# A change to a kernel

A Trainium2 kernel in raw Bass. Each change is traced through the code before it is run; then its result is given, and at the end why.

## The inputs

From the reference program:

~~~python
D_MODEL = 1024
BATCH = 1
SEQ = 256
DEPTH = 2
CHUNK = 64
N_MIXERS = 2
POOL_WINDOWS = (2, 4, 8, 16)
N_POOL_GROUPS = len(POOL_WINDOWS)
POOL_GROUP_DIM = D_MODEL // N_POOL_GROUPS
HEAD_DIM = 64
N_HEADS = D_MODEL // HEAD_DIM
Q_BLOCK = 128
D_FF_DENSE = ((8 * D_MODEL // 3 + 127) // 128) * 128
N_EXPERTS = 8
TOP_K = 2
D_FF_EXPERT = 7 * D_MODEL // 2
RMS_EPS = 1e-6
N_POOL_LAYERS = (DEPTH + 1) // 2
N_ATTN_LAYERS = DEPTH // 2
N_DENSE_LAYERS = (DEPTH + 1) // 2
N_MOE_LAYERS = DEPTH // 2
NEG_INF = -1e30
kernel_name = "hybrid_pool_fox_moe_trunk"
_drawn_inputs = setup_inputs
def setup_inputs(seed: int = 0) -> dict:
    key = jax.random.key(seed)
    ks = jax.random.split(key, 16)
    D, H = D_MODEL, N_HEADS
    def nrm(k, shape, fan_in):
        return jax.random.normal(k, shape, jnp.float32) * (fan_in ** -0.5)
    x = jax.random.normal(ks[0], (BATCH, SEQ, D), jnp.float32)
    norm_g = 1.0 + 0.05 * jax.random.normal(ks[1], (DEPTH, 4, D), jnp.float32)
    pool_w = nrm(ks[2], (N_POOL_LAYERS, N_POOL_GROUPS, POOL_GROUP_DIM, POOL_GROUP_DIM), POOL_GROUP_DIM)
    pool_scale = 1.0 + 0.1 * jax.random.normal(ks[3], (N_POOL_LAYERS, D), jnp.float32)
    attn_w_in = nrm(ks[4], (N_ATTN_LAYERS, D, 3 * D + H), D)
    attn_b_f = 3.0 + 0.5 * jax.random.normal(ks[5], (N_ATTN_LAYERS, H), jnp.float32)
    attn_w_out = nrm(ks[6], (N_ATTN_LAYERS, D, D), D)
    ffn_w_gate = nrm(ks[7], (N_DENSE_LAYERS, D, D_FF_DENSE), D)
    ffn_w_up = nrm(ks[8], (N_DENSE_LAYERS, D, D_FF_DENSE), D)
    ffn_w_down = nrm(ks[9], (N_DENSE_LAYERS, D_FF_DENSE, D), D_FF_DENSE)
    moe_w_router = nrm(ks[10], (N_MOE_LAYERS, D, N_EXPERTS), D)
    moe_w_gate = nrm(ks[11], (N_MOE_LAYERS, N_EXPERTS, D, D_FF_EXPERT), D)
    moe_w_up = nrm(ks[12], (N_MOE_LAYERS, N_EXPERTS, D, D_FF_EXPERT), D)
    moe_w_down = nrm(ks[13], (N_MOE_LAYERS, N_EXPERTS, D_FF_EXPERT, D), D_FF_EXPERT)
    return {"x": x, "norm_g": norm_g, "pool_w": pool_w, "pool_scale": pool_scale,
            "attn_w_in": attn_w_in, "attn_b_f": attn_b_f, "attn_w_out": attn_w_out,
            "ffn_w_gate": ffn_w_gate, "ffn_w_up": ffn_w_up, "ffn_w_down": ffn_w_down,
            "moe_w_router": moe_w_router, "moe_w_gate": moe_w_gate,
            "moe_w_up": moe_w_up, "moe_w_down": moe_w_down}
def setup_inputs(seed=0):
    import zlib
    import numpy as np
    out = dict(_drawn_inputs(seed))
    spreads = {}
    factors = {}
    for name, (base, spread) in spreads.items():
        noise = np.random.default_rng([zlib.crc32(name.encode()), seed]).standard_normal(out[name].shape)
        drawn = base * np.exp(spread * noise) if base else spread * noise
        out[name] = __import__('jax').numpy.asarray(drawn.astype(out[name].dtype))
    for name, factor in factors.items():
        out[name] = (out[name] * factor).astype(out[name].dtype)
    return out
~~~

## The kernel

This version passes the check below. Parts that the changes do not touch are left out, as marked.

~~~python
from contextlib import ExitStack
import numpy as np
import concourse.bass as bass
from concourse import mybir
P = 128
D = 1024
KB = D // P
T = 256
TB = T // P
HALF = 512
POOL_WINDOWS = (2, 4, 8, 16)
POOL_G = len(POOL_WINDOWS)
H = 16
HD = D // H
F_DENSE = 2816
FG = 256
N_FG = F_DENSE // FG
E = 8
F_EXP = 3584
N_EG = F_EXP // HALF
EPS = 1e-6
NEG_INF = -1e30
UNIT = 2048
RAW_SLOTS = 7
SPLIT_SLOTS = 3
FFN_U0 = 1
V_U0 = FFN_U0 + 3 * N_FG
QK_U0 = V_U0 + 4
OUT_U0 = QK_U0 + H // 2
MOE_U0 = OUT_U0 + 4
ROUND_UNITS = 6 * N_EG
SELECT_STEPS = 10
X_ROUNDS = 3
C_IDENT = 0
C_TRI = 128
C_ONES = 256
C_TRIS = 384
C_MASK = 512
C_IOTA = 896
C_ALL = 1024
WARM_START = 30
WARM = (40, 30, 10, 20)
def select(eng, ops, chain, before, gpos, gpos_next, slots_step, gate, sel, sel2, gsel, consts, ready,
           ready_count, done, ALU):
    iota = consts[:, C_IOTA:C_IOTA + P]
    ops.tensor_tensor(gpos_next[:, :, :], gpos[:, :, :], slots_step[:, :, :], ALU.subtract).then_inc(chain, 1)
    n = 1
    for tb in range(TB):
        for i, to in enumerate((sel, sel2)):
            ops.tensor_scalar(to[:, tb, :], iota, gpos[:, tb, i:i + 1], None, ALU.is_equal).then_inc(chain, 1)
            n += 1
    eng.wait_ge(chain, before + n)
    for tb in range(TB):
        ops.tensor_tensor(gsel[:, tb, :], sel[:, tb, :], gate[:, tb, 0:1].to_broadcast([P, P]),
                          ALU.mult).then_inc(chain, 1)
        n += 1
    eng.wait_ge(chain, before + n)
    ops.tensor_tensor(sel[:, :, :], sel[:, :, :], sel2[:, :, :], ALU.add).then_inc(ready, 1)
    eng.wait_ge(ready, ready_count)
    for tb in range(TB):
        ops.tensor_tensor(sel2[:, tb, :], sel2[:, tb, :], gate[:, tb, 1:2].to_broadcast([P, P]),
                          ALU.mult).then_inc(chain, 1)
        n += 1
    eng.wait_ge(chain, before + n)
    ops.tensor_tensor(gsel[:, :, :], gsel[:, :, :], sel2[:, :, :], ALU.add).then_inc(chain, 1)
    n += 1
    ops.tensor_scalar(gpos[:, :, :], gpos_next[:, :, :], 0.0, None, ALU.add).then_inc(done, 1)
    return n
def trunk(nc, x_d, norm_g, pool_w, pool_scale, w_in, b_f, w_out, ffn_gate, ffn_up, ffn_down,
# ... lines 70 to 74 left out
    ALU = mybir.AluOpType
    ACT = mybir.ActivationFunctionType
    AX = mybir.AxisListType
    with ExitStack() as ctx:
        def sb(name, shape, dt=f32):
            return ctx.enter_context(nc.sbuf_tensor(name, shape, dt))
        def sem(name):
            return ctx.enter_context(nc.semaphore(name))
# ... lines 83 to 86 left out
        xn = sb("xn", [P, TB, D])
        h_hi = sb("h_hi", [P, KB, T], f32r)
        h_lo = sb("h_lo", [P, KB, T], f32r)
        with nc.sbuf_tensor("o_hi", [P, KB, T], f32r) as o_hi:
            pass
        y = sb("y", [P, TB, D])
        gain = sb("gain", [P, 2, D])
        consts = sb("consts", [P, C_ALL])
        sums = sb("sums", [P, 8, TB, 2])
        root_t = sb("root_t", [P, 5, TB])
        rstd = sb("rstd", [P, 8, TB])
# ... lines 98 to 105 left out
        with nc.sbuf_tensor("bands", [P, POOL_G, 3 * P], f32) as bands, \
                nc.sbuf_tensor("scale", [P, D], f32) as scale:
            pass
        with ExitStack() as attn:
            def sa(name, shape, dt=f32):
                return attn.enter_context(nc.sbuf_tensor(name, shape, dt))
            head_row = sa("head_row", [H, H, P])
            qk = sa("qk", [P, 2 * T])
            v = sa("v", [P, TB, D])
            logit = sa("logit", [P, 2, 3 * P])
            pT = sa("pT", [P, 2, 3 * P])
            o_lo = sa("o_lo", [P, KB, T], f32r)
            fz = sa("fz", [H, T])
            fe = sa("fe", [H, T])
            fl = sa("fl", [H, T])
            ncT = sa("ncT", [H, T])
            mx = sa("mx", [P, H // 2, 4])
            nmx = sa("nmx", [P, H // 2, 4])
            den = sa("den", [P, H // 2, 4])
            rden = sa("rden", [P, H // 2, 4])
        ye = sb("ye", [P, D])
        sel = sb("sel", [P, TB, P])
        gsel = sb("gsel", [P, TB, P])
# ... lines 129 to 148 left out
        bank = [ctx.enter_context(nc.psum_tensor(f"bank{i}", [P, HALF], f32)) for i in range(8)]
        ident = consts[:, C_IDENT:C_IDENT + P]
# ... lines 151 to 153 left out
        unit_used = sem("unit_used")
# ... lines 155 to 158 left out
        heads_in = sem("heads_in")
        small_in = sem("small_in")
        gain_first = [sem("gain_first0"), sem("gain_first1")]
        gain_in = [sem("gain_in0"), sem("gain_in1")]
        out_in = sem("out_in")
# ... lines 164 to 168 left out
        h_lo_done = sem("h_lo_done")
# ... lines 170 to 172 left out
        yg_done = sem("yg_done")
        x_done = sem("x_done")
# ... lines 175 to 185 left out
        ncT_done = sem("ncT_done")
# ... lines 187 to 210 left out
        he_hi_done = sem("he_hi_done")
        he_lo_done = sem("he_lo_done")
        ye_act = sem("ye_act")
        ye_dve = sem("ye_dve")
        sc_psum = sem("sc_psum")
        acc_done = sem("acc_done")
        sel_ready = sem("sel_ready")
        pool_step = sem("pool_step")
        landed, on_slot = [], [0] * RAW_SLOTS
        for u in range(MOE_U0):
            on_slot[u % RAW_SLOTS] += 32 if QK_U0 <= u < OUT_U0 else 16
            landed.append(on_slot[u % RAW_SLOTS])
        landed += [on_slot[u % RAW_SLOTS] + 16 for u in range(MOE_U0, MOE_U0 + SPLIT_SLOTS)]
        def moe_landed(r, j):
            s = (MOE_U0 + j) % RAW_SLOTS
            return r * (16 * ROUND_UNITS // RAW_SLOTS) + (on_slot[s] + 16 * (j // RAW_SLOTS + 1))
        def u_gate(g):
            return FFN_U0 + (0 if g == 0 else 3 * g - 1 + 0)
        def u_up(g):
            return u_gate(g) + 1
        def u_down(g):
            return FFN_U0 + (3 * g + 4 if g < N_FG - 1 else 3 * g + 2)
        def j_gate(g):
            return 0 if g == 0 else 6 * g - 2
        def j_up(g):
            return j_gate(g) + 2
        def j_down(g):
            return 6 * g + 8 if g < N_EG - 1 else 6 * g + 4
        def sq_at(n, tb):
            if n == 0:
                return tb + 1
            if n == 7:
                return 20 + 2 * tb + 2
            before, pre = 2 + 6 * ((n - 1) // 2), n % 2 == 0
            if n in (3, 4):
                return before + (4 + tb + 1 if pre else 2 * tb + 2)
            return before + 3 * tb + (3 if pre else 2)
        def part(t, s, n):
            return t[:, s, :].rearrange("p (b n) -> p b n", n=n)
        def input_part(t, phase, b):
            if phase == 0:
                return t[:, 2 * b:2 * b + 2, :]
            return t[:, 4 * (b % 2):4 * (b % 2) + 4, (b // 2) * P:(b // 2 + 1) * P]
        def bank_blocks(phase, b):
            return bank[b][:, :].rearrange("p (b n) -> p b n", n=T if phase == 0 else P)
        block = ctx.enter_context(nc.Block())
        @block.sync
        def _(sp):
            def rows(w, first, blocks, col, n):
                return w[first * P:(first + blocks) * P, col:col + n].rearrange("(b p) n -> p b n", p=P)
            def load(u, src, n):
                if u >= RAW_SLOTS:
                    sp.wait_ge(lo_ready, u - RAW_SLOTS + 1)
                sp.dma_start(part(raw, u % RAW_SLOTS, n), src).then_inc(raw_in[u % RAW_SLOTS], 16)
# ... lines 265 to 289 left out
            for j in range(H // 2):
                u = QK_U0 + j
                sp.wait_ge(lo_ready, u - RAW_SLOTS + 1)
                for i in range(2):
                    sp.dma_start(part(raw, u % RAW_SLOTS, T)[:, :, i * P:(i + 1) * P],
# ... lines 295 to 297 left out
            def expert(r, e):
                gate_e = moe_gate[0, bass.ds(e, 1), :, :].rearrange("a k n -> (a k) n")
                up_e = moe_up[0, bass.ds(e, 1), :, :].rearrange("a k n -> (a k) n")
                down_e = moe_down[0, bass.ds(e, 1), :, :].rearrange("a k n -> (a k) n")
                def load_e(j, src, n):
                    s = (MOE_U0 + j) % RAW_SLOTS
                    sp.wait_ge(lo_ready, r * ROUND_UNITS + (MOE_U0 + j - RAW_SLOTS + 1))
                    sp.dma_start(part(raw, s, n), src).then_inc(raw_in[s], 16)
                for g in range(-1, N_EG):
                    for i in range(2):
                        if g < N_EG - 1:
                            load_e(j_gate(g + 1) + i, rows(gate_e, 4 * i, 4, (g + 1) * HALF, HALF), HALF)
                    for i in range(2):
                        if g < N_EG - 1:
                            load_e(j_up(g + 1) + i, rows(up_e, 4 * i, 4, (g + 1) * HALF, HALF), HALF)
                    for i in range(2):
                        if g >= 0:
                            load_e(j_down(g) + i, rows(down_e, 4 * g + 2 * i, 2, 0, D), D)
            with sp.Fori(0, E) as r:
                expert(r, r)
            sp.wait_ge(rtab_done, 1)
            rounds = sp.value_load(rtab_i[0:1, 0:1], min_val=E, max_val=E + X_ROUNDS)
            for i in range(X_ROUNDS):
                e_x = sp.value_load(rtab_i[0:1, 1 + i:2 + i], min_val=0, max_val=E - 1)
                with sp.If(rounds > E + i):
                    expert(E + i, e_x)
            for tb in range(TB):
                sp.wait_ge(x_done, 2 * 3 + tb + 1)
                sp.dma_start(out_d[0, tb * P:(tb + 1) * P, :], x[:, tb, :]).then_inc(out_in, 16)
            sp.wait_ge(out_in, 16 * TB)
        @block.scalar
        def _(sc):
            def split_hi(slot, raw_slot, arrived, used):
                sc.wait_ge(raw_in[raw_slot], arrived)
                if used is not None:
                    sc.wait_ge(unit_used, used)
                nc.scalar.activation(w_hi[:, slot, :], raw[:, raw_slot, :], ACT.Copy).then_inc(hi_ready, 1)
            def hi(u):
                split_hi(u % SPLIT_SLOTS, u % RAW_SLOTS, landed[u],
                         u - SPLIT_SLOTS + 1 if u >= SPLIT_SLOTS else None)
            def squares(n, tb):
                if n:
                    sc.wait_ge(x_done, n - 2 + tb + 1)
                nc.scalar.activation(xn[:, tb, :], x[:, tb, :], ACT.Square,
                                     accum_out=sums[:, n, tb, 0:1]).then_inc(sq_done, 1)
            def post_squares(n, tb, source, ready, squared, after=None):
                sc.wait_ge(*ready)
                for half in range(2):
                    if half == 1 and after is not None:
                        sc.wait_ge(yg_done, after)
                    nc.scalar.activation(squared(tb, half), source(tb, half), ACT.Square,
                                         accum_out=sums[:, n, tb, half:half + 1]).then_inc(sq_done, 1)
            def in_xn(tb, half):
                return xn[:, tb, half * HALF:(half + 1) * HALF]
            def in_v(tb, half):
                return v[:, tb, half * HALF:(half + 1) * HALF]
            def in_bank(tb, half):
                return bank[2 * tb + half][:, :]
            def in_y(tb, half):
                return y[:, tb, half * HALF:(half + 1) * HALF]
            def input_hi(phase, blocks=range(TB)):
                for b in [2 * tb + i for tb in blocks for i in range(2)]:
                    sc.wait_ge(tr_done, 4 * phase + b + 1)
                    nc.scalar.activation(input_part(h_hi, phase, b), bank_blocks(phase, b),
                                         ACT.Copy).then_inc(h_hi_done, 1)
# ... lines 363 to 378 left out
            def silu_group(q, used):
                sc.wait_ge(unit_used, used)
                if q is not None:
                    sc.wait_ge(act_done, q)
                nc.scalar.activation(silu[:, :], bank[0][:, :], ACT.Silu).then_inc(silu_done, 1)
            def aT_high(q):
                sc.wait_ge(aT_psum, q)
                nc.scalar.activation(aT_hi[:, :], bank[2][:, :],
                                     ACT.Copy).then_inc(aT_hi_done, 1)
            hi(3)
            silu_group(None, u_gate(0) + 1)
            for g in range(N_FG):
                if g < N_FG - 1:
# ... lines 392 to 394 left out
                    if g > 0:
                        sc.wait_ge(unit_used, u_down(g - 1) + 1)
                    aT_high(g + 1)
                    hi(u_down(g) + 1)
                else:
                    hi(V_U0)
                    sc.wait_ge(unit_used, u_down(g - 1) + 1)
                    aT_high(g + 1)
                    hi(V_U0 + 1)
            def ffn_out(tb, half):
                return bank[4 + 2 * tb + half][:, :]
            post_squares(3, 0, ffn_out, (y0_psum, 2), in_xn, after=3)
            post_squares(3, 1, ffn_out, (unit_used, V_U0), in_xn)
            squares(4, 0)
            input_hi(2, [0])
            squares(4, 1)
            input_hi(2, [1])
            hi(V_U0 + 2)
            sc.wait_ge(fz_done, 1)
            nc.scalar.activation(fe[:, :], fe[:, :], ACT.Exp, scale=-1.0).then_inc(fe_done, 1)
            sc.wait_ge(fe_done, 1)
            nc.scalar.activation(fl[:, :], fe[:, :], ACT.Ln, bias=1.0).then_inc(fl_done, 1)
            hi(V_U0 + 3)
            hi(QK_U0)
            for half in range(2):
                sc.wait_ge(unit_used, V_U0 + 2 * half + 2)
                for tb in range(TB):
                    nc.scalar.activation(v[:, tb, half * HALF:(half + 1) * HALF], bank[4 + 2 * half + tb][:, :],
                                         ACT.Copy).then_inc(v_done, 1)
                if half == 0:
                    hi(QK_U0 + 1)
            def pT_copy(j):
                for i in range(2):
                    sc.wait_ge(pT_psum, 2 * j + i + 1)
                    if j > 0:
                        sc.wait_ge(o_psum, j)
                    nc.scalar.activation(pT[:, i, :], bank[4 + i][:, 0:3 * P], ACT.Copy).then_inc(pT_done, 1)
            def out_hi(j):
                sc.wait_ge(o_psum, j + 1)
                nc.scalar.activation(o_hi[:, j, :], bank[6][:, 0:T], ACT.Copy).then_inc(o_hi_done, 1)
            for j in range(H // 2):
                hi(QK_U0 + j + 2)
                sc.wait_ge(unit_used, QK_U0 + j + 1)
                if j > 0:
                    sc.wait_ge(s_psum, 2 * j)
# ... lines 440 to 453 left out
            def attn_out(tb, half):
                return bank[(1, 2, 3, 7)[2 * tb + half]][:, :]
# ... lines 456 to 465 left out
            def he_hi(r1):
                for i in range(2):
                    sc.wait_ge(he_psum, r1 * 2 - (1 - i))
                    nc.scalar.activation(h_hi[:, 4 * i:4 * i + 4, 0:P], bank_blocks(3, 6 + i),
                                         ACT.Copy).then_inc(he_hi_done, 1)
# ... lines 471 to 474 left out
                def hi_e(j):
                    split_hi((MOE_U0 + j) % SPLIT_SLOTS, (MOE_U0 + j) % RAW_SLOTS, moe_landed(r, j),
                             r * ROUND_UNITS + (MOE_U0 + j - SPLIT_SLOTS + 1))
                def used(j):
                    return r * ROUND_UNITS + (MOE_U0 + j + 1)
# ... lines 480 to 511 left out
        def _(ve):
            steps = [0]
            def link(ins):
                steps[0] += 1
                ins.then_inc(dve, 1)
                ve.wait_ge(dve, steps[0])
            def split_lo(slot, raw_slot, ready):
                ve.wait_ge(hi_ready, ready)
                nc.vector.tensor_tensor(w_lo[:, slot, :], raw[:, raw_slot, :], w_hi[:, slot, :].bitcast(f32),
                                        ALU.subtract).then_inc(lo_ready, 1)
            def lo(u):
                split_lo(u % SPLIT_SLOTS, u % RAW_SLOTS, u + 1)
            def root(n, first, blocks=1):
                m, m4, r, t, p = (root_t[:, i, first:first + blocks] for i in range(5))
                total = sums[:, n, first:first + blocks, 0]
                ve.wait_ge(sq_done, sq_at(n, first + blocks - 1))
                if n % 2:
                    link(nc.vector.tensor_tensor(total, total, sums[:, n, first:first + blocks, 1], ALU.add))
                nc.vector.tensor_scalar(m4, total, 0.25 / D, 0.25 * EPS, ALU.mult, ALU.add)
                link(nc.vector.tensor_scalar(m, total, 1.0 / D, EPS, ALU.mult, ALU.add))
                link(nc.vector.tensor_scalar(r.bitcast(i32), m.bitcast(i32), -0.5, float(0x5F3759DF),
                                             ALU.mult, ALU.add))
                for scaled, op in ((m, "newton"), (m4, None)):
                    if blocks == 1:
                        link(nc.vector.scalar_tensor_tensor(t, r, scaled, r, ALU.mult, ALU.mult))
                    else:
                        link(nc.vector.tensor_tensor(t, r, r, ALU.mult))
                        link(nc.vector.tensor_tensor(t, t, scaled, ALU.mult))
                    if op:
                        link(nc.vector.scalar_tensor_tensor(r, t, -3.0, r, ALU.add, ALU.mult))
                link(nc.vector.tensor_scalar(p, t, -3.0 / 16, 5.0 / 8, ALU.mult, ALU.add))
                link(nc.vector.tensor_tensor(p, p, t, ALU.mult))
                link(nc.vector.scalar_tensor_tensor(rstd[:, n, first:first + blocks], p, -15.0 / 16, r,
                                                    ALU.add, ALU.mult))
            def gain_landed(n):
                if n < 2:
                    ve.wait_ge(gain_first[n], 16)
                else:
                    ve.wait_ge(gain_in[n % 2], 16 * (n // 2))
            def norm_x(n, tb):
                gain_landed(n)
                nc.vector.scalar_tensor_tensor(xn[:, tb, :], x[:, tb, :], rstd[:, n, tb:tb + 1],
                                               gain[:, n % 2, :], ALU.mult, ALU.mult).then_inc(xn_done, 1)
            def add_normed(n, tb, scaled):
                nc.vector.scalar_tensor_tensor(x[:, tb, :], scaled[:, tb, :], rstd[:, n, tb:tb + 1], x[:, tb, :],
                                               ALU.mult, ALU.add).then_inc(x_done, 1)
# ... lines 558 to 570 left out
            def scaled_ready():
                ve.wait_ge(yg_done, yg[0])
            yg = [0]
            def input_lo(phase, blocks=range(TB)):
                for b in [2 * tb + i for tb in blocks for i in range(2)]:
                    ve.wait_ge(h_hi_done, 4 * phase + b + 1)
                    nc.vector.tensor_tensor(input_part(h_lo, phase, b), bank_blocks(phase, b),
                                            input_part(h_hi, phase, b).bitcast(f32),
                                            ALU.subtract).then_inc(h_lo_done, 1)
# ... lines 580 to 588 left out
            def pooled(tb):
                ve.wait_ge(*((y0_psum, 1), (unit_used, 1))[tb])
                for half in range(2):
                    cols = slice(half * HALF, (half + 1) * HALF)
                    nc.vector.tensor_tensor(y[:, tb, cols], bank[4 + 2 * tb + half][:, :], scale[:, cols],
                                            ALU.mult).then_inc(y_done, 1)
            def pooled_gain(tb):
                ve.wait_ge(y_done, 2 * tb + 2)
                nc.vector.tensor_tensor(xn[:, tb, :], y[:, tb, :], gain[:, 1, :], ALU.mult).then_inc(yg_done, 1)
                yg[0] += 1
# ... lines 599 to 620 left out
            def gated(q, used):
                ve.wait_ge(silu_done, q)
                ve.wait_ge(unit_used, used)
                ve.wait_ge(aT_psum, q - 1) if not isinstance(q, int) or q > 1 else None
                nc.vector.tensor_tensor(act[:, :], silu[:, :], bank[1][:, :], ALU.mult).then_inc(act_done, 1)
            def aT_low(q):
                ve.wait_ge(aT_hi_done, q)
                nc.vector.tensor_tensor(aT_lo[:, :], bank[2][:, :], aT_hi[:, :].bitcast(f32),
                                        ALU.subtract).then_inc(aT_lo_done, 1)
            lo(3)
            gated(1, u_up(0) + 1)
# ... lines 632 to 642 left out
            def ffn_out(tb, half):
                return bank[4 + 2 * tb + half][:, :]
# ... lines 645 to 652 left out
            input_lo(2, [0])
            scaled_ready()
            add_normed(3, 1, y)
            root(4, 1)
            norm_x(4, 1)
            input_lo(2, [1])
            ve.wait_ge(small_in, 48)
            ve.wait_ge(f_psum, 1)
            link(nc.vector.tensor_scalar(fz[:, :], bank[2][0:H, 0:T], bf[:, 0:1], None, ALU.add))
            nc.vector.scalar_tensor_tensor(fe[:, :], fz[:, :], -1.0, fz[:, :], ALU.mult, ALU.max).then_inc(fz_done, 1)
            link(nc.vector.tensor_scalar(fz[:, :], fz[:, :], -1.0, 0.0, ALU.mult, ALU.max))
            lo(V_U0 + 2)
            ve.wait_ge(fl_done, 1)
            link(nc.vector.tensor_tensor(fz[:, :], fz[:, :], fl[:, :], ALU.add))
            nc.vector.tensor_tensor_scan(ncT[:, :], fz[:, :], fz[:, :], 0.0, ALU.add, ALU.bypass).then_inc(ncT_done, 1)
            lo(V_U0 + 3)
            lo(QK_U0)
            lo(QK_U0 + 1)
            def out_lo(j):
                ve.wait_ge(o_hi_done, j + 1)
                nc.vector.tensor_tensor(o_lo[:, j, :], bank[6][:, 0:T], o_hi[:, j, :].bitcast(f32),
                                        ALU.subtract).then_inc(o_lo_done, 1)
            for j in range(H // 2):
                lo(QK_U0 + j + 2)
# ... lines 677 to 682 left out
                for i in range(2):
# ... lines 684 to 692 left out
                    nc.vector.tensor_scalar(nmx[:, j, 2 * i:2 * i + 2], mx[:, j, 2 * i:2 * i + 2], -1.0, None,
                                            ALU.mult).then_inc(mx_done, 1)
                for i in range(2):
                    ve.wait_ge(exp_done, 4 * j + 2 * i + 2)
# ... lines 697 to 704 left out
            def attn_out(tb, half):
                return bank[(1, 2, 3, 7)[2 * tb + half]][:, :]
# ... lines 707 to 769 left out
            for tb in range(TB):
                nc.vector.scalar_tensor_tensor(sel[:, tb, :], iota, gpos[:, tb, 1:2], sel2[:, tb, :], ALU.is_equal,
                                               ALU.add).then_inc(sel_ready, 1)
            for tb in range(TB):
                step = nc.vector.tensor_scalar(gsel[:, tb, :], iota, gpos[:, tb, 0:1], gate[:, tb, 0:1],
# ... lines 775 to 780 left out
            link(nc.vector.tensor_tensor(gsel[:, :, :], gsel[:, :, :], sel2[:, :, :], ALU.add))
            nc.vector.tensor_scalar(gpos[:, :, :], gpos[:, :, :], float(-P), None, ALU.add).then_inc(sel_done, 1)
            link(nc.vector.tensor_scalar(rtab[:, 0:1], ctab[0:1, 3, E - 1:E], float(E), None, ALU.add))
            for i in range(X_ROUNDS):
# ... lines 785 to 788 left out
            def he_lo(r1):
                for i in range(2):
                    ve.wait_ge(he_hi_done, r1 * 2 - (1 - i))
                    nc.vector.tensor_tensor(h_lo[:, 4 * i:4 * i + 4, 0:P], bank_blocks(3, 6 + i),
                                            h_hi[:, 4 * i:4 * i + 4, 0:P].bitcast(f32),
                                            ALU.subtract).then_inc(he_lo_done, 1)
            lo(MOE_U0 + 2)
            he_lo(1)
            for tb in range(TB):
                nc.vector.memset(y[:, tb, :], 0.0).then_inc(acc_done, 1)
            ve.wait_ge(rtab_done, 1)
            rounds = ve.value_load(rtab_i[0:1, 0:1], min_val=E, max_val=E + X_ROUNDS)
            with ve.Fori(0, rounds) as r:
                def lo_e(j):
                    split_lo((MOE_U0 + j) % SPLIT_SLOTS, (MOE_U0 + j) % RAW_SLOTS, r * ROUND_UNITS + (MOE_U0 + j + 1))
                def used(j):
                    return r * ROUND_UNITS + (MOE_U0 + j + 1)
# ... lines 806 to 826 left out
                he_lo(r + 2)
                ve.wait_ge(unit_used, used(ROUND_UNITS - 1))
                nc.vector.tensor_copy(ye[:, HALF:D], bank[5][:, :]).then_inc(ye_dve, 1)
                with ve.If(r < rounds - 1):
                    lo_e(ROUND_UNITS + 1)
                    lo_e(ROUND_UNITS + 2)
                ve.wait_ge(acc_done, r * 4 + 2)
                for tb in range(TB):
                    ve.wait_ge(sc_psum, r * 2 + (tb + 1))
                    for half in range(2):
                        cols = slice(half * HALF, (half + 1) * HALF)
                        nc.vector.tensor_tensor(y[:, tb, cols], y[:, tb, cols], bank[4 + 2 * tb + half][:, :],
                                                ALU.add).then_inc(acc_done, 1)
            ve.wait_ge(acc_done, rounds * 4 + 2)
            gain_landed(7)
            for tb in range(TB):
                nc.vector.tensor_tensor(xn[:, tb, :], y[:, tb, :], gain[:, 1, :], ALU.mult).then_inc(yg_done, 1)
                yg[0] += 1
            root(7, 0, TB)
            scaled_ready()
            for tb in range(TB):
                add_normed(7, tb, xn)
        @block.tensor
        def _(pe):
            mm = nc.tensor.matmul
            def three(out, a_hi, a_lo, b_hi, b_lo, first, last):
                mm(out, a_hi, b_hi, start=first, stop=False)
                mm(out, a_hi, b_lo, start=False, stop=False)
                return mm(out, a_lo, b_hi, start=False, stop=last)
            def keep_warm(n, source=ident):
                for _ in range(n):
                    mm(bank[0][:, 0:P], source, source, start=True, stop=True)
            def weights(u, n):
                s = u % SPLIT_SLOTS
                pe.wait_ge(lo_ready, u + 1)
                return part(w_hi, s, n), part(w_lo, s, n)
            def input_transposed(phase, tb):
                pe.wait_ge(xn_done, 2 * phase + tb + 1)
                for i in range(2):
                    for k in range(4):
                        c = (4 * i + k) * P
                        step = nc.tensor.transpose(bank[2 * tb + i][:, k * P:(k + 1) * P], xn[:, tb, c:c + P],
                                                   ident)
                    step.then_inc(tr_done, 1)
            def three_t(to, wide, n):
                for k in range(KB):
                    step = three(to, wide[:, k, 0:n], wide[:, k, n:2 * n], h_hi[:, k, :], h_lo[:, k, :],
                                 k == 0, k == KB - 1)
                return step
# ... lines 876 to 879 left out
            def pool_first(k):
                mm(bank[k // 2][:, (k % 2) * T:(k % 2 + 1) * T], xn[:, 0, k * P:(k + 1) * P], bands[:, k // 2, 0:T],
                   start=True, stop=False)
            def pool_second(k):
                return mm(bank[k // 2][:, (k % 2) * T + P:(k % 2 + 1) * T], xn[:, 1, k * P:(k + 1) * P],
                          bands[:, k // 2, T:T + P], start=False, stop=True)
            for k in range(0, KB, 2):
                pool_first(k)
            pe.wait_ge(xn_done, 2)
            for k in range(0, KB, 2):
                pool_second(k)
                pool_first(k + 1)
                pool_second(k + 1).then_inc(tr_done, 1)
            pe.wait_ge(h_lo_done, 4)
            hi, lo = weights(0, FG)
            for tb in range(TB):
                tok = slice(tb * P, (tb + 1) * P)
                for g in range(POOL_G):
                    to = bank[4 + 2 * tb + g // 2][:, (g % 2) * FG:(g % 2 + 1) * FG]
                    for i in range(2):
                        k = 2 * g + i
                        step = three(to, h_hi[:, k, tok], h_lo[:, k, tok], hi[:, k, :], lo[:, k, :], i == 0, i == 1)
                step.then_inc((y0_psum, unit_used)[tb], 1)
            pe.wait_ge(consts_in, 16)
            keep_warm(WARM[0])
            def ffn_in(u, to, blocks=range(TB)):
                hi, lo = weights(u, FG)
                for tb in blocks:
                    tok = slice(tb * P, (tb + 1) * P)
                    for k in range(KB):
                        step = three(to[:, tb * FG:(tb + 1) * FG], h_hi[:, k, tok], h_lo[:, k, tok],
                                     hi[:, k, :], lo[:, k, :], k == 0, k == KB - 1)
                if TB - 1 in blocks:
                    step.then_inc(unit_used, 1)
            def transpose_act(q, sources):
                pe.wait_ge(act_done, q)
                pe.wait_ge(aT_lo_done, q - 1) if not isinstance(q, int) or q > 1 else None
                for i, source in enumerate(sources):
                    step = nc.tensor.transpose(bank[2][:, i * P:(i + 1) * P], source, ident)
                step.then_inc(aT_psum, 1)
            for tb in range(TB):
                input_transposed(1, tb)
                pe.wait_ge(h_lo_done, 4 + 2 * tb + 2)
                ffn_in(u_gate(0), bank[0], [tb])
                ffn_in(u_up(0), bank[1], [tb])
            pe.wait_ge(x_done, 2)
            for g in range(N_FG):
                if g < N_FG - 1:
# ... lines 928 to 944 left out
            def v_unit(i, blocks=range(TB)):
                hi, lo = weights(V_U0 + i, HALF)
                for tb in blocks:
                    tok = slice(tb * P, (tb + 1) * P)
                    for k in range(4):
                        kb = 4 * (i % 2) + k
                        step = three(bank[4 + 2 * (i // 2) + tb][:, :], h_hi[:, kb, tok], h_lo[:, kb, tok],
                                     hi[:, k, :], lo[:, k, :], kb == 0, kb == KB - 1)
                if TB - 1 in blocks:
                    step.then_inc(unit_used, 1)
# ... lines 955 to 964 left out
            def head_outputs(j):
                for i in range(2):
                    pe.wait_ge(p_done, 2 * j + i + 1)
                    if j > 0:
                        pe.wait_ge(pT_done, 2 * (j - 1) + i + 1)
                    nc.tensor.transpose(bank[4 + i][:, 0:P], logit[:, i, 0:P], ident)
                    nc.tensor.transpose(bank[4 + i][:, P:2 * P], logit[:, i, P:2 * P], ident)
                    nc.tensor.transpose(bank[4 + i][:, 2 * P:3 * P], logit[:, i, 2 * P:3 * P], ident).then_inc(pT_psum, 1)
                if j > 0:
                    pe.wait_ge(o_lo_done, j)
                for i in range(2):
                    pe.wait_ge(pT_done, 2 * j + i + 1)
                    c = (2 * j + i) * HD
                    to = bank[6][i * HD:(i + 1) * HD, :]
                    mm(to[:, 0:T], v[:, 0, c:c + HD], pT[:, i, 0:T], start=True, stop=False)
                    step = mm(to[:, P:T], v[:, 1, c:c + HD], pT[:, i, T:3 * P], start=False, stop=True)
                step.then_inc(o_psum, 1)
            for j in range(H // 2):
                hi, lo = weights(QK_U0 + j, T)
                if j == 0:
                    pe.wait_ge(v_done, 4)
                    pe.wait_ge(heads_in, 16)
                    pe.wait_ge(ncT_done, 1)
                for i in range(2):
                    for k in range(KB):
                        cols = slice(i * P, (i + 1) * P)
                        step = three(bank[0][:, i * T:(i + 1) * T], hi[:, k, cols], lo[:, k, cols],
                                     h_hi[:, k, :], h_lo[:, k, :], k == 0, k == KB - 1)
                step.then_inc(unit_used, 1)
                if j > 0:
                    head_outputs(j - 1)
                pe.wait_ge(q_done, j + 1)
                pe.wait_ge(k_done, j + 1)
                for i in range(2):
                    if j > 0:
                        pe.wait_ge(mx_done, 2 * (j - 1) + i + 1)
                    h0 = i * HD
                    for b in range(TB):
                        to = bank[1 + i][:, b * P:b * P + (b + 1) * P]
                        mm(to, qk[h0:h0 + HD, b * P:(b + 1) * P], qk[h0:h0 + HD, T:T + (b + 1) * P],
                           start=True, stop=False)
                        step = mm(to, head_row[:, 2 * j + i, :], ncT[:, 0:(b + 1) * P], start=False, stop=True)
                    step.then_inc(s_psum, 1)
            head_outputs(H // 2 - 1)
            pe.wait_ge(o_lo_done, H // 2)
            pe.wait_ge(mx_done, H)
            for w, tb in ((0, 0), (0, 1), (1, 0), (2, 0), (3, 0), (1, 1), (2, 1), (3, 1)):
                hi, lo = weights(OUT_U0 + w, D)
# ... lines 1013 to 1019 left out
                if w == 3 and tb == 0:
                    step.then_inc(y0_psum, 1)
                if tb == 1:
                    step.then_inc(unit_used, 1)
            keep_warm(WARM[2])
            input_transposed(3, 0)
            input_transposed(3, 1)
            pe.wait_ge(h_lo_done, 4 * 4)
            three_t(bank[4][0:E, 0:T], wr2, E).then_inc(lgT_psum, 1)
            pe.wait_ge(lgT_done, 1)
            for tb in range(TB):
                step = nc.tensor.transpose(bank[5][:, tb * E:(tb + 1) * E], lgT[:, tb * P:(tb + 1) * P], ident[0:E, 0:E])
            step.then_inc(lg_psum, 1)
            pe.wait_ge(m_done, 1)
            ones, before = consts[:, C_ONES:C_ONES + P], consts[:, C_TRIS:C_TRIS + P]
            mm(bank[5][:, 0:E], before, mboth[:, 0, :], start=True, stop=True)
            mm(bank[5][:, E:2 * E], ones, mboth[:, 0, :], start=True, stop=False)
            mm(bank[5][:, E:2 * E], before, mboth[:, 1, :], start=False, stop=True)
            mm(bank[5][:, 2 * E:3 * E], ones, mboth[:, 0, :], start=True, stop=False)
            mm(bank[5][:, 2 * E:3 * E], ones, mboth[:, 1, :], start=False, stop=True).then_inc(rank_psum, 1)
            def gather(r1):
                pe.wait_ge(sel_ready, r1 + 1)
                for k in range(KB):
                    for tb in range(TB):
                        step = mm(bank[6 + k // 4][:, (k % 4) * P:(k % 4 + 1) * P], xn[:, tb, k * P:(k + 1) * P],
                                  sel[:, tb, :], start=(tb == 0), stop=(tb == 1))
                    if k % 4 == 3:
                        step.then_inc(he_psum, 1)
# ... lines 1048 to 1051 left out
            with pe.Fori(0, rounds) as r:
                def weights_e(j, n):
                    s = (MOE_U0 + j) % SPLIT_SLOTS
                    pe.wait_ge(lo_ready, r * ROUND_UNITS + (MOE_U0 + j + 1))
                    return part(w_hi, s, n), part(w_lo, s, n)
                def expert_in(j, to, tokens=None):
                    for i in range(2):
                        if tokens is not None:
                            pe.wait_ge(he_lo_done, tokens + i)
                        hi, lo = weights_e(j + i, HALF)
                        for k in range(4):
                            kb = 4 * i + k
                            step = three(to[:, :], h_hi[:, kb, 0:P], h_lo[:, kb, 0:P], hi[:, k, :], lo[:, k, :],
                                         kb == 0, kb == KB - 1)
                        step.then_inc(unit_used, 1)
                q0 = r * N_EG + N_FG
                pe.wait_ge(silu_done, q0)
# ... lines 1069 to 1075 left out
                for g in range(N_EG):
# ... lines 1077 to 1086 left out
                    if g == 0:
                        pe.wait_ge(acc_done, r * 4 + 2)
                    for i in range(2):
                        hi, lo = weights_e(j_down(g) + i, D)
                        for half in range(2):
                            cols = slice(half * HALF, (half + 1) * HALF)
                            for f in range(2):
                                blk = slice((2 * i + f) * P, (2 * i + f + 1) * P)
                                step = three(bank[4 + half][:, :], aT_hi[:, blk], aT_lo[:, blk], hi[:, f, cols],
                                             lo[:, f, cols], g == 0 and i == 0 and f == 0,
                                             g == N_EG - 1 and i == 1 and f == 1)
                        step.then_inc(unit_used, 1)
                pe.wait_ge(ye_act, r + 1)
                pe.wait_ge(ye_dve, r + 1)
# ... lines 1101 to 1109 left out
        def _(po):
            free = {2: (xn_done, 2), 3: (x_done, 2), 4: (xn_done, 4), 5: (x_done, 4), 6: (xn_done, 6), 7: (x_done, 6)}
            for n in range(2, 8):
                po.wait_ge(*free[n])
                po.dma_start(gain[:, n % 2, :],
                             norm_g[n // 4, n % 4:n % 4 + 1, :].to_broadcast([P, D])).then_inc(gain_in[n % 2], 16)
                if n == 2:
                    po.wait_ge(y_done, 4)
                    po.dma_start(head_row[:, :, :], heads_d).then_inc(heads_in, 16)
            po.wait_ge(rtab_done, 1)
            rounds = po.value_load(rtab_i[0:1, 0:1], min_val=E, max_val=E + X_ROUNDS)
            with po.Fori(0, rounds) as r:
                po.wait_ge(gT_psum, r + 1)
                po.wait_ge(sel_done, r + 1)
                assert select(po, nc.gpsimd, pool_step, r * SELECT_STEPS, gpos, gpos_next, slots_step, gate, sel, sel2,
                              gsel, consts, sel_ready, r + 3, sel_done, ALU) == SELECT_STEPS
_INS = ["x", "norm_g", "pool_w", "pool_scale", "attn_w_in", "attn_b_f", "attn_w_out", "ffn_w_gate", "ffn_w_up",
        "ffn_w_down", "moe_w_router", "moe_w_gate", "moe_w_up", "moe_w_down"]
def _constants():
    s, t = np.arange(P)[:, None], np.arange(P)[None, :]
    c = np.zeros((P, C_ALL), np.float32)
    c[:, C_IDENT:C_IDENT + P] = s == t
    c[:, C_TRI:C_TRI + P] = s <= t
    c[:, C_ONES:C_ONES + P] = 1
    c[:, C_TRIS:C_TRIS + P] = s < t
    causal = np.where(t <= s, 0, NEG_INF)
    c[:, C_MASK:C_MASK + P] = causal
    c[:, C_MASK + 2 * P:C_MASK + 3 * P] = causal
    c[:, C_IOTA:C_IOTA + P] = t
    tok = np.arange(T)
    bands = np.zeros((P, POOL_G, 3 * P), np.float32)
    for g, w in enumerate(POOL_WINDOWS):
        full = ((tok[:, None] <= tok[None, :]) & (tok[:, None] > tok[None, :] - w)) / np.minimum(tok + 1, w)[None, :]
        full = full - np.eye(T)
        bands[:, g, 0:T] = full[0:P]
        bands[:, g, T:] = full[P:, P:]
    heads = np.zeros((H, H, P), np.float32)
    for h in range(H):
        heads[h, h, :] = 1
    return {"consts": c, "bands": bands, "heads": heads}
def kernel(**inputs):
    import concourse.bacc as bacc
    from concourse.bass_utils import run_bass_kernel_spmd
    nc = bacc.Bacc("TRN2", target_bir_lowering=False, num_devices=1)
    arrays, args = {}, []
    for name, a in [(n, np.ascontiguousarray(inputs[n])) for n in _INS] + list(_constants().items()):
        arrays[f"in_{name}"] = a
        args.append(nc.dram_tensor(f"in_{name}", a.shape, mybir.dt.from_np(a.dtype), kind="ExternalInput").ap())
    args.append(nc.dram_tensor("out_x", (1, T, D), mybir.dt.float32, kind="ExternalOutput").ap())
    trunk(nc, *args)
    result = run_bass_kernel_spmd(nc, [arrays], core_ids=[0])
    return result.results[0]["out_x"]
~~~

## The check

Each version is built for the chip and then run in the instruction-level simulator with its race detector on. The run must end, and the outputs must be finite and agree with the reference within bounds. A version can fail by a data race, a semaphore race, a deadlock, NaN or inf, wrong values, a read of memory that it has not written, or a refusal by the build. The simulator fills memory that was never written with NaN and refuses most reads of bytes that still belong to an earlier tile.

## Change 1, to the kernel above

~~~diff
--- before.py
+++ after.py
@@ -38,8 +38,8 @@
 C_MASK = 512
 C_IOTA = 896
 C_ALL = 1024
-WARM_START = 30
-WARM = (40, 30, 10, 20)
+WARM_START = 24
+WARM = (56, 30, 10, 12, 28, 8)
 def select(eng, ops, chain, before, gpos, gpos_next, slots_step, gate, sel, sel2, gsel, consts, ready,
            ready_count, done, ALU):
     iota = consts[:, C_IOTA:C_IOTA + P]
@@ -109,7 +109,7 @@
         with ExitStack() as attn:
             def sa(name, shape, dt=f32):
                 return attn.enter_context(nc.sbuf_tensor(name, shape, dt))
-            head_row = sa("head_row", [H, H, P])
+            head_row = sa("head_row", [32 + H, H, P], f32r)
             qk = sa("qk", [P, 2 * T])
             v = sa("v", [P, TB, D])
             logit = sa("logit", [P, 2, 3 * P])
@@ -119,6 +119,7 @@
             fe = sa("fe", [H, T])
             fl = sa("fl", [H, T])
             ncT = sa("ncT", [H, T])
+            ncT2 = sa("ncT2", [32 + H, T], f32r)
             mx = sa("mx", [P, H // 2, 4])
             nmx = sa("nmx", [P, H // 2, 4])
             den = sa("den", [P, H // 2, 4])
@@ -214,6 +215,7 @@
         ye_dve = sem("ye_dve")
         sc_psum = sem("sc_psum")
         acc_done = sem("acc_done")
+        pool_scaled = sem("pool_scaled")
         sel_ready = sem("sel_ready")
         pool_step = sem("pool_step")
         landed, on_slot = [], [0] * RAW_SLOTS
@@ -322,9 +324,11 @@
                 with sp.If(rounds > E + i):
                     expert(E + i, e_x)
             for tb in range(TB):
-                sp.wait_ge(x_done, 2 * 3 + tb + 1)
-                sp.dma_start(out_d[0, tb * P:(tb + 1) * P, :], x[:, tb, :]).then_inc(out_in, 16)
-            sp.wait_ge(out_in, 16 * TB)
+                for half in range(2):
+                    cols = slice(half * HALF, (half + 1) * HALF)
+                    sp.wait_ge(x_done, 2 * 3 + 2 * tb + half + 1)
+                    sp.dma_start(out_d[0, tb * P:(tb + 1) * P, cols], x[:, tb, cols]).then_inc(out_in, 16)
+            sp.wait_ge(out_in, 16 * 2 * TB)
         @block.scalar
         def _(sc):
             def split_hi(slot, raw_slot, arrived, used):
@@ -410,12 +414,12 @@
             squares(4, 1)
             input_hi(2, [1])
             hi(V_U0 + 2)
+            hi(V_U0 + 3)
+            hi(QK_U0)
             sc.wait_ge(fz_done, 1)
             nc.scalar.activation(fe[:, :], fe[:, :], ACT.Exp, scale=-1.0).then_inc(fe_done, 1)
             sc.wait_ge(fe_done, 1)
             nc.scalar.activation(fl[:, :], fe[:, :], ACT.Ln, bias=1.0).then_inc(fl_done, 1)
-            hi(V_U0 + 3)
-            hi(QK_U0)
             for half in range(2):
                 sc.wait_ge(unit_used, V_U0 + 2 * half + 2)
                 for tb in range(TB):
@@ -656,17 +660,24 @@
             root(4, 1)
             norm_x(4, 1)
             input_lo(2, [1])
+            lo(V_U0 + 2)
+            lo(V_U0 + 3)
             ve.wait_ge(small_in, 48)
             ve.wait_ge(f_psum, 1)
             link(nc.vector.tensor_scalar(fz[:, :], bank[2][0:H, 0:T], bf[:, 0:1], None, ALU.add))
             nc.vector.scalar_tensor_tensor(fe[:, :], fz[:, :], -1.0, fz[:, :], ALU.mult, ALU.max).then_inc(fz_done, 1)
             link(nc.vector.tensor_scalar(fz[:, :], fz[:, :], -1.0, 0.0, ALU.mult, ALU.max))
-            lo(V_U0 + 2)
+            lo(QK_U0)
             ve.wait_ge(fl_done, 1)
             link(nc.vector.tensor_tensor(fz[:, :], fz[:, :], fl[:, :], ALU.add))
-            nc.vector.tensor_tensor_scan(ncT[:, :], fz[:, :], fz[:, :], 0.0, ALU.add, ALU.bypass).then_inc(ncT_done, 1)
-            lo(V_U0 + 3)
-            lo(QK_U0)
+            nc.vector.tensor_tensor_scan(ncT[:, :], fz[:, :], fz[:, :], 0.0, ALU.add, ALU.bypass).then_inc(dve, 1)
+            steps[0] += 1
+            nc.vector.memset(ncT2[:, :].bitcast(f32), 0.0).then_inc(dve, 1)
+            steps[0] += 1
+            ve.wait_ge(dve, steps[0])
+            link(nc.vector.tensor_copy(ncT2[0:H, :], ncT[:, :]))
+            nc.vector.tensor_tensor(ncT2[32:32 + H, :], ncT[:, :], ncT2[0:H, :].bitcast(f32),
+                                    ALU.subtract).then_inc(ncT_done, 1)
             lo(QK_U0 + 1)
             def out_lo(j):
                 ve.wait_ge(o_hi_done, j + 1)
@@ -794,8 +805,6 @@
                                             ALU.subtract).then_inc(he_lo_done, 1)
             lo(MOE_U0 + 2)
             he_lo(1)
-            for tb in range(TB):
-                nc.vector.memset(y[:, tb, :], 0.0).then_inc(acc_done, 1)
             ve.wait_ge(rtab_done, 1)
             rounds = ve.value_load(rtab_i[0:1, 0:1], min_val=E, max_val=E + X_ROUNDS)
             with ve.Fori(0, rounds) as r:
@@ -839,13 +848,16 @@
                                                 ALU.add).then_inc(acc_done, 1)
             ve.wait_ge(acc_done, rounds * 4 + 2)
             gain_landed(7)
-            for tb in range(TB):
-                nc.vector.tensor_tensor(xn[:, tb, :], y[:, tb, :], gain[:, 1, :], ALU.mult).then_inc(yg_done, 1)
-                yg[0] += 1
+            nc.vector.tensor_tensor(xn[:, 1, :], y[:, 1, :], gain[:, 1, :], ALU.mult).then_inc(yg_done, 1)
+            yg[0] += 1
             root(7, 0, TB)
             scaled_ready()
-            for tb in range(TB):
-                add_normed(7, tb, xn)
+            ve.wait_ge(pool_scaled, 1)
+            for tb in range(TB):
+                for half in range(2):
+                    cols = slice(half * HALF, (half + 1) * HALF)
+                    nc.vector.scalar_tensor_tensor(x[:, tb, cols], xn[:, tb, cols], rstd[:, 7, tb:tb + 1],
+                                                   x[:, tb, cols], ALU.mult, ALU.add).then_inc(x_done, 1)
         @block.tensor
         def _(pe):
             mm = nc.tensor.matmul
@@ -853,9 +865,9 @@
                 mm(out, a_hi, b_hi, start=first, stop=False)
                 mm(out, a_hi, b_lo, start=False, stop=False)
                 return mm(out, a_lo, b_hi, start=False, stop=last)
-            def keep_warm(n, source=ident):
+            def keep_warm(n, source=ident, to=bank[0]):
                 for _ in range(n):
-                    mm(bank[0][:, 0:P], source, source, start=True, stop=True)
+                    mm(to[:, 0:P], source, source, start=True, stop=True)
             def weights(u, n):
                 s = u % SPLIT_SLOTS
                 pe.wait_ge(lo_ready, u + 1)
@@ -890,11 +902,12 @@
                 pool_second(k)
                 pool_first(k + 1)
                 pool_second(k + 1).then_inc(tr_done, 1)
-            pe.wait_ge(h_lo_done, 4)
             hi, lo = weights(0, FG)
             for tb in range(TB):
                 tok = slice(tb * P, (tb + 1) * P)
                 for g in range(POOL_G):
+                    if tb == 0:
+                        pe.wait_ge(h_lo_done, g + 1)
                     to = bank[4 + 2 * tb + g // 2][:, (g % 2) * FG:(g % 2 + 1) * FG]
                     for i in range(2):
                         k = 2 * g + i
@@ -1003,7 +1016,7 @@
                         to = bank[1 + i][:, b * P:b * P + (b + 1) * P]
                         mm(to, qk[h0:h0 + HD, b * P:(b + 1) * P], qk[h0:h0 + HD, T:T + (b + 1) * P],
                            start=True, stop=False)
-                        step = mm(to, head_row[:, 2 * j + i, :], ncT[:, 0:(b + 1) * P], start=False, stop=True)
+                        step = mm(to, head_row[:, 2 * j + i, :], ncT2[:, 0:(b + 1) * P], start=False, stop=True)
                     step.then_inc(s_psum, 1)
             head_outputs(H // 2 - 1)
             pe.wait_ge(o_lo_done, H // 2)
@@ -1023,6 +1036,7 @@
                     step.then_inc(unit_used, 1)
             keep_warm(WARM[2])
             input_transposed(3, 0)
+            keep_warm(WARM[4], to=bank[5])
             input_transposed(3, 1)
             pe.wait_ge(h_lo_done, 4 * 4)
             three_t(bank[4][0:E, 0:T], wr2, E).then_inc(lgT_psum, 1)
@@ -1030,6 +1044,7 @@
             for tb in range(TB):
                 step = nc.tensor.transpose(bank[5][:, tb * E:(tb + 1) * E], lgT[:, tb * P:(tb + 1) * P], ident[0:E, 0:E])
             step.then_inc(lg_psum, 1)
+            keep_warm(WARM[5])
             pe.wait_ge(m_done, 1)
             ones, before = consts[:, C_ONES:C_ONES + P], consts[:, C_TRIS:C_TRIS + P]
             mm(bank[5][:, 0:E], before, mboth[:, 0, :], start=True, stop=True)
@@ -1115,7 +1130,10 @@
                              norm_g[n // 4, n % 4:n % 4 + 1, :].to_broadcast([P, D])).then_inc(gain_in[n % 2], 16)
                 if n == 2:
                     po.wait_ge(y_done, 4)
-                    po.dma_start(head_row[:, :, :], heads_d).then_inc(heads_in, 16)
+                    po.dma_start(head_row[:, :, :], heads_d.bitcast(f32r)).then_inc(heads_in, 16)
+            po.wait_ge(unit_used, MOE_U0)
+            for tb in range(TB):
+                nc.gpsimd.memset(y[:, tb, :], 0.0).then_inc(acc_done, 1)
             po.wait_ge(rtab_done, 1)
             rounds = po.value_load(rtab_i[0:1, 0:1], min_val=E, max_val=E + X_ROUNDS)
             with po.Fori(0, rounds) as r:
@@ -1123,6 +1141,9 @@
                 po.wait_ge(sel_done, r + 1)
                 assert select(po, nc.gpsimd, pool_step, r * SELECT_STEPS, gpos, gpos_next, slots_step, gate, sel, sel2,
                               gsel, consts, sel_ready, r + 3, sel_done, ALU) == SELECT_STEPS
+            po.wait_ge(gain_in[1], 16 * 3)
+            po.wait_ge(acc_done, rounds * 4 + 2)
+            nc.gpsimd.tensor_tensor(xn[:, 0, :], y[:, 0, :], gain[:, 1, :], ALU.mult).then_inc(pool_scaled, 1)
 _INS = ["x", "norm_g", "pool_w", "pool_scale", "attn_w_in", "attn_b_f", "attn_w_out", "ffn_w_gate", "ffn_w_up",
         "ffn_w_down", "moe_w_router", "moe_w_gate", "moe_w_up", "moe_w_down"]
 def _constants():
@@ -1143,9 +1164,9 @@
         full = full - np.eye(T)
         bands[:, g, 0:T] = full[0:P]
         bands[:, g, T:] = full[P:, P:]
-    heads = np.zeros((H, H, P), np.float32)
+    heads = np.zeros((32 + H, H, P), np.float32)
     for h in range(H):
-        heads[h, h, :] = 1
+        heads[h, h, :] = heads[32 + h, h, :] = 1
     return {"consts": c, "bands": bands, "heads": heads}
 def kernel(**inputs):
     import concourse.bacc as bacc
~~~

### Trace

1. Hunks in order.
 - `WARM_START`, `WARM`: repeat counts, now six entries.
 - `head_row` becomes [48, 16, 128] f32r; new `ncT2` [48, 256] f32r; new semaphore `pool_scaled`.
 - sync: the output leaves in four half-row DMAs (`x_done` 7..10, `out_in` 64).
 - scalar: `hi(V_U0 + 3)`, `hi(QK_U0)` move ahead of `fz_done`.
 - vector: `lo` calls move; the scan increments `dve`; `ncT2` is built; the `y` memsets go; the tail does only `xn[:, 1, :]` and adds in halves.
 - tensor: `keep_warm` gains `to`, with two new calls on banks 5 and 0; the `h_lo_done` wait is split per group; the score matmul takes `ncT2`.
 - gpsimd: `head_row` DMA as f32r, `y` memsets, `xn[:, 0, :]` scaling. Host `heads` becomes 48 rows.

2. Space and aliases. `head_row` stays at 16*128*4 = 8192 bytes per partition. `ncT2` adds 1024 bytes and moves only `mx`, `nmx`, `den`, `rden`. Some tile lines are left out, so no total can be formed. `bands` plus `scale` take 10240 bytes, the range of `head_row` and `qk`, so `ncT2` lies beyond them. The head DMA now writes partitions 0..47 over `bands`. It is still behind `po.wait_ge(y_done, 4)`, which follows both pool outputs, hence the band matmuls and the `scale` reads.

3. Is the f32r load legal? Source and destination are both f32r on the GpSimd queue, and the Trainium skill puts casting DMAs there too, so either reading is served. Shapes agree: `heads` is (48, 16, 128) and so is the tile.

4. Bytes of `ncT2`. The memset covers all 48 rows through an f32 view, and zero has the same value in either format. The next lines raise `steps[0]` twice for the two `dve` increments (scan, memset), then wait, so the copy into rows 0..15 sees both finished. The copy is a `link`, so the subtraction sees rounded rows. The subtraction has both inputs at partition 0 and its output at 32: same-quadrant inputs, so the hang condition is not met. Rows 16..31 are zero in both operands. Rows 32..47 of `heads` repeat the one-hot, so the product is hi + lo, close to the former fp32. `ncT_done` is raised by the last writer, and PE waits on it and on `heads_in` before `j == 0`. Whether the builder objects to the f32 memset feeding an f32r operand is not settled by the printed lines; the Trainium skill does not say.

5. Score matmul. K grows from 16 to 48 from partition 0; both operands share those partitions; out is 128 by at most 256. It continues the `qk` group with `start=False` on columns that group's first matmul wrote. For i = 1 the `qk` operand starts at partition 64 and `head_row` at 0, so two row positions write one bank, one after the other in the PE queue. The skill warns about row tiles running concurrently in one bank. A 48-row operand stays within rows 0..63, disjoint from 64..127 as the 16-row one was, so the pairing is of the same kind as before. No new kind of pair arises.

6. Reordered splits: can a cycle form? `hi(V_U0 + 3)` needs `unit_used >= V_U0 + 1`, and `hi(QK_U0)` needs `V_U0 + 2`, that is `v_unit(0)` and `v_unit(1)`. Those need the splits of V_U0 and V_U0+1, whose `hi` is issued at the FFN end and whose `lo` must come before `lo(V_U0 + 2)`, and `h_lo` from `input_lo(2, [1])`, all earlier. DVE reaches `lo(V_U0 + 3)` without needing `f_psum`, and PE's forget-gate product needs nothing after that point on DVE. ScalarE then waits for `fz_done`; DVE raises it before `lo(QK_U0)`, whose `hi_ready` came before ScalarE's wait. `fl_done` follows. `hi(QK_U0 + 1)` needs `V_U0 + 2`, and `lo(QK_U0 + 1)` comes last. Unit order is ascending on both engines, so counts and slots keep their meaning.

7. Pool-layer wait. For tb = 0, g = 0 needs `h_lo_done >= 1` and reads blocks 0, 1; `input_part` phase 0 with b = 0 writes exactly 0, 1. g = 3 needs 4 and reads 6, 7. tb = 1 follows with 4 already met. Outputs go to banks 4..7 while DVE reads banks 0..3. `keep_warm(WARM[0])` on bank 0 comes after the wait for 4.

8. Warm matmuls on bank 5. Its last attention reader is `pT_copy`; PE waited `pT_done` for the last head pair before using `pT`. The logit transposes write bank 5 later on the same engine, and each transpose overwrites. The call on bank 0 follows `h_lo_done >= 16`, so ScalarE and DVE have read the transposed input there. Indices 4 and 5 exist in `WARM`.

9. The `y` memsets on Pool. `o_hi` shares `y`'s bytes. The wait `unit_used >= MOE_U0` means the (3, 1) output matmul finished; every earlier PE reader of `o_hi` precedes it on PE, and DVE's reads in `out_lo` are covered by PE's wait for `o_lo_done` before the output matmuls. Could DVE or ScalarE still use `y` as scratch for norm 3 or 5? `scale_bank` is partly left out, but Pool has already passed `free[7] = (x_done, 6)`, which is both adds of norm 5, after their scaled rows and squares. So those uses are ordered. The old DVE memset stood later, but the printed lines show no `y` use between.

10. `acc_done` with two incrementers. Pool gives 1 and 2. DVE waits for `r * 4 + 2`, 2 at r = 0, before its first increment, so its 3..6 cannot mix with Pool's. At r = 1 it waits for 6, at r = 7 for 30; with 8 rounds the end is 34. PE's wait of 2 at g = 0 is met by Pool only. Pool reaches the memsets before `rtab_done` and needs nothing from the MoE: no cycle.

11. Pool's tail. It waits `gain_in[1] >= 48` (n = 3, 5, 7: three times 16) and `acc_done >= rounds * 4 + 2`. The last gather's reads of `xn` precede `he_hi_done`, hence `he_lo` on DVE, hence the final `acc_done`. The operands are SBUF fp32, legal on GpSimd. It writes `xn` block 0 while DVE writes block 1: disjoint. DVE waits `pool_scaled >= 1` before reading. ScalarE's norm 7 squares may only read `y` at the same time; DVE formerly wrote `xn` here with no square wait either, and `root(7)` still waits on `sq_done`.

12. Output counts. Norms 1, 3, 5 give `x_done` 6; the four halves give 7..10. SP waits 7, 8, 9, 10 in (tb, half) order, matching DVE's loop. Only the final `out_in` wait of 64 uses that semaphore, and 4 * 16 is 64. `yg[0]` rises once where `yg_done` does.

13. No fault was followed to a failure. The riskiest new access is Pool's memset of `y` over `o_hi`; `po.wait_ge(unit_used, MOE_U0)` together with `(x_done, 6)` closes it. What remains open is the builder's view of the f32 memset under an f32r matmul operand. The forecast is a pass.

Verdict before the run: it passes the check (chance of passing: 84 in 100).

### Result

The version failed with a data race.

~~~text
PsumBankConflict: PSUM bank conflict (core 0): PE WRITE(bank2) and the earlier PE WRITE(bank2) both use PSUM bank 2, partitions 0-31, and nothing orders them: the earlier instruction is PE instruction #1743 and engine PE is only synchronized with PE instructions through #1738. PSUM collision: two Tensor Engine matmuls from different row tiles (stationary operands at SBUF partitions 64 and 0, tiling mode 64x128) write the same PSUM bank quadrant (partitions 0-127 and 0-127) without ordering. The PE array runs different row tiles of one tiling mode concurrently; on trn2 this is NRT error 1004 (PSUM_COLLISION) at 4 or more fp32 columns per matmul and silently wrong sums at 1-2 columns.
Prior Instruction I-4894 :  PE Matmult out=[dt.float32@bank2_set:[[512, 128], [1, 128]]] in=[dt.float32@qk_set+33024:[[512, 64], [1, 128]], dt.float32@qk_set+32768:[[512, 64], [1, 128]]] start_tensor_calc=True stop_tensor_calc=False tile_size=(64, 128) tile_position=(64, 0) 
Current Instruction I-4895 :  PE Matmult out=[dt.float32@bank2_set:[[512, 128], [1, 128]]] in=[dt.float32r@ncT2_set:[[256, 48], [1, 128]], dt.float32r@head_row_set+128:[[2048, 48], [1, 128]]] start_tensor_calc=False stop_tensor_calc=True tile_size=(64, 128) tile_position=(0, 0) 
~~~

## Trying a fix

The message names two PE writes of bank 2 for i = 1 and b = 0. The earlier reads `qk` at partitions 64..127, tile (64, 128) at position (64, 0). The current one reads `ncT2` and `head_row` over 48 partitions from 0. Forty-eight rows round up to a 64-row tile, at position (0, 0). Both are now in mode 64x128 on different row tiles, which the array may run concurrently. With 16 rows the score product took a 32-row tile, another mode, so step 5 is wrong to call the pairing unchanged. The lines that widened it to `32 + H` set this off. The repair must leave the 64-row mode. With the low part at partition 64, K is 80 and the tile spans all rows. Splitting hi and lo into 16-row products would pair row tiles 0 and 32.

~~~diff
--- before.py
+++ after.py
@@ -110,5 +110,5 @@
             def sa(name, shape, dt=f32):
                 return attn.enter_context(nc.sbuf_tensor(name, shape, dt))
-            head_row = sa("head_row", [32 + H, H, P], f32r)
+            head_row = sa("head_row", [64 + H, H, P], f32r)
             qk = sa("qk", [P, 2 * T])
             v = sa("v", [P, TB, D])
@@ -120,5 +120,5 @@
             fl = sa("fl", [H, T])
             ncT = sa("ncT", [H, T])
-            ncT2 = sa("ncT2", [32 + H, T], f32r)
+            ncT2 = sa("ncT2", [64 + H, T], f32r)
             mx = sa("mx", [P, H // 2, 4])
             nmx = sa("nmx", [P, H // 2, 4])
@@ -677,5 +677,5 @@
             ve.wait_ge(dve, steps[0])
             link(nc.vector.tensor_copy(ncT2[0:H, :], ncT[:, :]))
-            nc.vector.tensor_tensor(ncT2[32:32 + H, :], ncT[:, :], ncT2[0:H, :].bitcast(f32),
+            nc.vector.tensor_tensor(ncT2[64:64 + H, :], ncT[:, :], ncT2[0:H, :].bitcast(f32),
                                     ALU.subtract).then_inc(ncT_done, 1)
             lo(QK_U0 + 1)
@@ -1165,7 +1165,7 @@
         bands[:, g, 0:T] = full[0:P]
         bands[:, g, T:] = full[P:, P:]
-    heads = np.zeros((32 + H, H, P), np.float32)
+    heads = np.zeros((64 + H, H, P), np.float32)
     for h in range(H):
-        heads[h, h, :] = heads[32 + h, h, :] = 1
+        heads[h, h, :] = heads[64 + h, h, :] = 1
     return {"consts": c, "bands": bands, "heads": heads}
 def kernel(**inputs):
~~~

An 80-row operand takes a full-height tile, so the `qk` product at row 64 and the score product no longer share a tiling mode, as in the version that passed. Bytes per partition, semaphores and counts stay the same. Rows 16..63 are zero in both operands, and the memset and the DMA still cover every row read. The remaining risk is a fault later in the kernel that this stop hid, such as one in the Pool tail. Chance of passing: 85 in 100.

The patched version passed the check.

The run shows no row-tile collision and no second fault on the paths that it executed; the patched version was not run on a chip. It cures the fault by changing the tile, and adds no wait. "The repair must leave the 64-row mode" is too strict: a PE wait on the completion of the `qk` product, before the score product, would also order the two writes. The high and low parts stay in one product. The `head_row` load, `ncT2` with its memset, and the score matmul cover 80 rows instead of 48. "With 16 rows the score product took a 32-row tile" is an inference from the row count, as no message prints that tile. The full-height tile of the 80-row operand is inferred in the same way.

## Why change 1 failed

The rule is on the Trainium skill's PSUM page: different row tiles of one tiling mode must not write one bank quadrant together. The skill gives error 1004 at four or more columns, so the fault is one of the chip and not only of the simulator. Before the change, the 16 rows of `H` likely took a 32-row mode, and that difference of mode, not queue order, protected the pair.

The trace in hindsight. Step 5 went wrong. It found the exact pair and cited the skill's warning, but closed with "disjoint from 64..127 as the 16-row one was, so the pairing is of the same kind as before". Disjoint rows are the hazard, not the protection, since disjoint row tiles of one mode are those that can run concurrently. The tile height was never worked out. "One after the other in the PE queue" is issue order and does not separate row tiles. The printed `[32 + H, H, P]` and `h0 = i * HD` were enough to show it.

Step 13 therefore named the wrong riskiest access, the Pool memset of `y`. The f32 memset under an f32r operand, left open in steps 4 and 13, stands in the patched version, which passed. Step 6 also has one wrong count: `hi(QK_U0 + 1)` waits for `u - SPLIT_SLOTS + 1`, which is `V_U0 + 3` and not `V_U0 + 2`; that unit needs only splits issued earlier, so no cycle follows from it.

To carry over. When a change alters the row count or the start partition of a matmul operand, work out its row-tile height and position again, and compare them with each other matmul that writes the same PSUM bank. Writes from two different row tiles of one mode to one bank quadrant can collide when no wait orders them, even in consecutive instructions of one accumulation group.
